# A change to a kernel

A Trainium2 kernel in Tile for eight cores. Each change is traced through the code before it is run; then its result is given, and at the end why.

## The inputs

From the reference program:

~~~python
D_MODEL = 1024
BATCH = 1
SEQ = 1024
DEPTH = 1
N_DIFF_HEADS = 4
DIFF_HEAD_DIM = 64
DIFF_WIDTH = N_DIFF_HEADS * 2 * DIFF_HEAD_DIM
N_MLA_HEADS = 4
MLA_NOPE_DIM = 128
MLA_ROPE_DIM = 64
MLA_QK_DIM = MLA_NOPE_DIM + MLA_ROPE_DIM
MLA_V_DIM = 128
MLA_Q_RANK = 384
MLA_KV_RANK = 256
MLA_WIDTH = N_MLA_HEADS * MLA_V_DIM
MIX_WIDTH = DIFF_WIDTH + MLA_WIDTH
IN_WIDTH = 3 * DIFF_WIDTH + MLA_Q_RANK + MLA_KV_RANK + MLA_ROPE_DIM
IN_SPLITS = [DIFF_WIDTH, 2 * DIFF_WIDTH, 3 * DIFF_WIDTH,
             3 * DIFF_WIDTH + MLA_Q_RANK, 3 * DIFF_WIDTH + MLA_Q_RANK + MLA_KV_RANK]
D_FF = -(-8 * D_MODEL // (3 * 256)) * 256
N_MOD = 6
Q_BLOCK = 128
ROPE_THETA = 10000.0
EPS = 1e-6
kernel_name = "hybrid_diffattn_mla_adaln_block"
_drawn_inputs = setup_float32
def setup_float32(seed: int = 0) -> dict:
    key = jax.random.key(0)
    ks = jax.random.split(key, 24)
    f32 = jnp.float32
    def w(k, fan_in, fan_out, mult=1.0):
        return jax.random.normal(k, (DEPTH, fan_in, fan_out), f32) * (fan_in ** -0.5) * mult
    def gain(k, n):
        return 1.0 + 0.1 * jax.random.normal(k, (DEPTH, n), f32)
    gate_offset = jnp.repeat(jnp.array([0.0, 0.0, 1.0, 0.0, 0.0, 1.0], f32), D_MODEL)
    return {
        "x": jax.random.normal(ks[0], (BATCH, SEQ, D_MODEL), f32),
        "c": jax.random.normal(ks[1], (BATCH, D_MODEL), f32),
        "w_ada": w(ks[2], D_MODEL, N_MOD * D_MODEL, 0.1),
        "b_ada": 0.02 * jax.random.normal(ks[3], (DEPTH, N_MOD * D_MODEL), f32) + gate_offset[None],
        "g_mix": gain(ks[4], D_MODEL),
        "w_in": w(ks[5], D_MODEL, IN_WIDTH),
        "lambda_q1": 0.1 * jax.random.normal(ks[6], (DEPTH, DIFF_HEAD_DIM), f32),
        "lambda_k1": 0.1 * jax.random.normal(ks[7], (DEPTH, DIFF_HEAD_DIM), f32),
        "lambda_q2": 0.1 * jax.random.normal(ks[8], (DEPTH, DIFF_HEAD_DIM), f32),
        "lambda_k2": 0.1 * jax.random.normal(ks[9], (DEPTH, DIFF_HEAD_DIM), f32),
        "g_diff_out": gain(ks[10], 2 * DIFF_HEAD_DIM),
        "g_q_lat": gain(ks[11], MLA_Q_RANK),
        "w_q_up": w(ks[12], MLA_Q_RANK, N_MLA_HEADS * MLA_QK_DIM),
        "g_kv_lat": gain(ks[13], MLA_KV_RANK),
        "w_kv_up": w(ks[14], MLA_KV_RANK, N_MLA_HEADS * (MLA_NOPE_DIM + MLA_V_DIM)),
        "w_out": w(ks[15], MIX_WIDTH, D_MODEL),
        "g_ffn": gain(ks[16], D_MODEL),
        "w_ffn_gate": w(ks[17], D_MODEL, D_FF),
        "w_ffn_up": w(ks[18], D_MODEL, D_FF),
        "w_ffn_down": w(ks[19], D_FF, D_MODEL),
        "g_final": 1.0 + 0.1 * jax.random.normal(ks[20], (D_MODEL,), f32),
    }
def setup_float32(seed=0):
    import zlib
    import numpy as np
    out = dict(_drawn_inputs(seed))
    spreads = {}
    factors = {'lambda_q1': 200.0,
     'lambda_k2': 200.0,
     'g_q_lat': 6.939,
     'g_kv_lat': 4.117,
     'lambda_k1': 8.0}
    for name, (base, spread) in spreads.items():
        noise = np.random.default_rng([zlib.crc32(name.encode()), seed]).standard_normal(out[name].shape)
        drawn = base * np.exp(spread * noise) if base else spread * noise
        out[name] = __import__('jax').numpy.asarray(drawn.astype(out[name].dtype))
    for name, factor in factors.items():
        out[name] = (out[name] * factor).astype(out[name].dtype)
    return out
def setup_inputs():
    return {k: jnp.asarray(v).astype(jnp.bfloat16) for k, v in setup_float32(0).items()}
~~~

## The kernel

This version passes the check below. Lines that stand in the diff are not repeated here, as marked.

~~~python
import contextlib
import ml_dtypes
import numpy as np
from concourse import bass, mybir
F32 = mybir.dt.float32
BF = mybir.dt.bfloat16
HF = mybir.dt.float16
ACT = mybir.ActivationFunctionType
ALU = mybir.AluOpType
AX = mybir.AxisListType
P = 128
S = 1024
D = 1024
DFF = 2816
EPS = 1e-6
LAM0 = 0.2
NEG = -1e30
MLA_SCALE = 192 ** -0.5
G8 = [list(range(8))]
def input_shard_spec():
    allc = ("core_a", "core_b", "hbm")
    return {
        "x": (None, allc, None),
        "w_ada": (None, None, allc),
        "b_ada": (None, allc),
        "w_q_up": (None, None, ("core_a", "core_b")),
        "w_kv_up": (None, None, ("core_a", "core_b")),
    }
def const_tables():
    pos = np.arange(S)
    inv = 10000.0 ** (-np.arange(0, 64, 2, dtype=np.float64) / 64)
    ang = pos[:, None] * inv[None, :]
    cos, sin = np.cos(ang), np.sin(ang)
    q = np.arange(P)
    big = np.zeros((8, P, 1024), np.float64)
    for r in range(8):
        par, h = r % 2, r // 2
        own = np.concatenate([np.arange(P) + P * (2 * j + par) for j in range(4)])
        big[r, 0:32, 0:512] = cos[own].T
        big[r, 32:64, 0:512] = cos[own].T
        big[r, 64:96, 0:512] = -sin[own].T
        big[r, 96:128, 0:512] = sin[own].T
        big[r, :, 0:512] *= MLA_SCALE
        diag = np.where(q[:, None] >= q[None, :], 0.0, NEG)
        big[r, :, 512:640] = diag if par == 0 else 0.0
        big[r, :, 640:768] = NEG if par == 0 else diag
        tok = np.arange(P) + P * r
        big[r, :, 768:800] = cos[tok]
        big[r, :, 800:832] = cos[tok]
        big[r, :, 832:864] = -sin[tok]
        big[r, :, 864:896] = sin[tok]
        big[r, :, 896:1024] = np.eye(P)
    kp = np.zeros((8, 2, S), np.float64)
    for r in range(8):
        slope = 2.0 ** (-2.0 * (r // 2 + 1))
        kp[r, 0] = slope * (pos // 8 * 8)
        kp[r, 1] = slope * (pos % 8)
    return big.astype(ml_dtypes.bfloat16), kp.astype(ml_dtypes.bfloat16)
def kernel(tc, ins, outs):
    with contextlib.ExitStack() as st:
        st.enter_context(tc.manual_schedule(engines={mybir.EngineType.PE, mybir.EngineType.Activation, mybir.EngineType.DVE, mybir.EngineType.SP}))
        body(tc, ins, outs, st)
def body(tc, ins, outs, st):
    nc = tc.nc
    out = outs[0]
    V, A, G, PE, SP = nc.vector, nc.scalar, nc.gpsimd, nc.tensor, nc.sync
    big_np, kp_np = const_tables()
    big_d = nc.inline_tensor(big_np, name="tab_big")
    kp_d = nc.inline_tensor(kp_np, name="tab_kp")
    pid = nc.partition_id()
    par = pid % 2
    w_in = ins["w_in"][0]
    cp = st.enter_context(tc.sbuf_pool(name="cp", bufs=1))
    wk = st.enter_context(tc.sbuf_pool(name="wk", bufs=2))
    pp = st.enter_context(tc.sbuf_pool(name="pp", bufs=4))
    w1 = st.enter_context(tc.sbuf_pool(name="w1", bufs=1))
    ps = st.enter_context(tc.psum_pool(name="ps", bufs=4))
    pb = st.enter_context(tc.psum_pool(name="pb", bufs=2))
    ar = st.enter_context(tc.sbuf_pool(name="ar", bufs=1))
    AOFF, BOFF, COFF, DOFF = 0, 48128, 48128 + 45056, 48128 + 45056 + 32768
    boff = [BOFF]
    def btile(shape, dt, name):
        n = int(np.prod(shape[1:])) * (4 if dt == F32 else 2)
        t = ar.tile(shape, dt, name=name, offset=boff[0])
        boff[0] += (n + 31) // 32 * 32
        assert boff[0] <= COFF, (name, boff[0])
        return t
# ... lines 88 to 94 stand in the diff
    r0 = 0
    rowof = {}
    def load_row(key, n, eng):
        nonlocal r0
        rowof[key] = (r0, r0 + n)
        eng.dma_start(out=rows[r0:r0 + n, :], in_=ins[key][0].rearrange("(k p) -> k p", p=P))
        r0 += n
    big = cp.tile([P, 1024], BF, name="big")
# ... lines 103 to 109 stand in the diff
    NR = r0
    kp = btile([P, S], BF, "kp")
    G.memset(kp[:], 0.0)
    CS, mask = big[:, 0:512], big[:, 512:768]
    kcos, ksin, ident = big[:, 768:832], big[:, 832:896], big[:, 896:1024]
    lq = cp.tile([P, 4, 64], BF, name="lq")
    for i, key in enumerate(("lambda_q1", "lambda_k1", "lambda_q2", "lambda_k2")):
        G.dma_start(out=lq[:, i, :], in_=ins[key][0:1, :].broadcast_to([P, 64]))
    A.dma_start(out=kp[0:2, :], in_=kp_d[bass.ds(pid, 1), :, :].rearrange("o p f -> (o p) f"))
    A.dma_start(out=big[:, 0:512], in_=big_d[bass.ds(pid, 1), :, 0:512].rearrange("o p f -> (o p) f"))
    def spdma(out_, in_, after=None):
        i = SP.dma_start(out=out_, in_=in_)
        if after is not None:
            tc.add_manual_dep(i.ins, after.ins.name, mybir.DependencyInfo(mybir.DependencyClass.Sync, mybir.DependencyReason.DATA), reason="load gate")
    wada = ar.tile([P, 8, 768], BF, name="wada", offset=0)
# ... lines 125 to 135 stand in the diff
    wd = {}
    for i, nm in enumerate("kqv"):
        wd[nm] = ar.tile([P, 8, 512], BF, name="wd" + nm, offset=23552 + 8192 * i)
    wo = ar.tile([P, 8, D], BF, name="wo", offset=DOFF)
    gfin = cp.tile([P, D], BF, name="gfin")
    wg_src = ins["w_ffn_gate"][0].rearrange("(k p) n -> p k n", p=P)
    wu_src = ins["w_ffn_up"][0].rearrange("(k p) n -> p k n", p=P)
    wdn_src = ins["w_ffn_down"][0].rearrange("(k p) n -> p k n", p=P)
    FC = [(i, min(i + 512, DFF)) for i in range(0, DFF, 512)]
    wg, wu, wdn = {}, {}, {}
    def load_gu(i, which="gu", after=None):
        a, b = FC[i]
        off = (COFF if i in (0, 1, 4, 5) else BOFF) + 16384 * (i % 2)
        for w, nm, src, o in ((wg, "g", wg_src, 0), (wu, "u", wu_src, 8192)):
            if nm in which:
                w[i] = ar.tile([P, 8, 512], BF, name="w%s%d" % (nm, i), offset=off + o)
                spdma(w[i][:, :, 0:b - a], src[:, :, a:b], after)
                after = None
    def load_dn(i, after=None):
        e = min(4 * i + 4, 22)
        wdn[i] = ar.tile([P, e - 4 * i, D], BF, name="wdn%d" % i, offset=8192 * i)
# ... lines 157 to 162 stand in the diff
    epst = cp.tile([P, 1], F32, name="epst")
    V.memset(epst[:], EPS)
    qz = []
    for s in range(2):
        q_ = btile([P, 4, P], BF, "qz%d" % s)
        V.memset(q_[64 * (1 - s):64 * (2 - s), :, :], 0.0)
        qz.append(q_)
# ... lines 170 to 178 stand in the diff
        r = wk.tile([P, n], F32, name="rs" + nm)
        A.activation(r[:], t[:], ACT.Exp, scale=-0.5)
        return r
    ce = cp.tile([P, 8], F32, name="ce")
    A.activation(ce[:], c_sb[:], ACT.Exp, scale=-1.0)
    V.tensor_scalar(ce[:], ce[:], 1.0, None, op0=ALU.add)
# ... lines 185 to 191 stand in the diff
    def colsof(key):
        a, b = rowof[key]
        return cols[:, a:b]
    junk = w1.tile([P, D], BF, name="junk")
    msx = wk.tile([P, 1], F32, name="msx")
    A.activation(junk[:], x_sb[:], ACT.Square, scale=D ** -0.5, accum_out=msx[:])
    rx = rstd_of(msx[:], 1, "x", epst[:])
    xn = w1.tile([P, D], HF, name="xn")
    V.tensor_scalar(xn[:], x_sb[:], rx[:], None, op0=ALU.mult)
    mp = bank()
    for j in range(6):
# ... lines 203 to 211 stand in the diff
    spdma(wqp[:, :, 0:64], wq_src[:, :, 128:192])
# ... lines 213 to 219 stand in the diff
    af = cp.tile([P, 8], F32, name="af")
    def transpose_mod(src, hT, scale_cols, shift_cols, mid):
        bs = []
        for g in range(2):
            b = bank()
            for k in range(4):
                kk = 4 * g + k
                PE.matmul(b[:, k * P:(k + 1) * P], lhsT=src[:, kk * P:(kk + 1) * P], rhs=ident, start=True, stop=True)
            bs.append(b)
        mid()
        for k in (0, 4, 1, 5, 2, 6, 3, 7):
            b = bs[k // 4]
            sc, sh = scale_cols[:, k:k + 1], shift_cols[:, k:k + 1]
            sl = slice((k % 4) * P, (k % 4 + 1) * P)
            if k < 4:
                V.tensor_scalar(hT[:, k, :], b[:, sl], sc, sh, op0=ALU.mult, op1=ALU.add)
            else:
                A.activation(hT[:, k, :], b[:, sl], ACT.Identity, scale=sc, bias=sh)
# ... lines 238 to 286 stand in the diff
    V.reduce_sum(ls[:], lp[:], axis=AX.X)
    le = cp.tile([P, 2], F32, name="le")
    A.activation(le[:], ls[:], ACT.Exp)
    lam = cp.tile([P, 8], F32, name="lam")
    V.scalar_tensor_tensor(lam[:, 0:1], in0=le[:, 0:1], scalar=LAM0, in1=le[:, 1:2], op0=ALU.add, op1=ALU.subtract)
    V.tensor_scalar(lam[:, 1:2], lam[:, 0:1], -1.0, 1.0, op0=ALU.mult, op1=ALU.max)
    V.tensor_tensor(lam[:, 2:3], lam[:, 1:2], lam[:, 0:1], op=ALU.max)
    V.reciprocal(lam[:, 3:4], lam[:, 2:3])
    V.scalar_tensor_tensor(lam[:, 4:5], in0=lam[:, 0:1], scalar=-1.0, in1=lam[:, 3:4], op0=ALU.mult, op1=ALU.mult)
    V.scalar_tensor_tensor(lam[:, 5:6], in0=lam[:, 3:4], scalar=EPS, in1=lam[:, 3:4], op0=ALU.mult, op1=ALU.mult)
    rs, nls, epsd = lam[:, 3:4], lam[:, 4:5], lam[:, 5:6]
# ... lines 298 to 314 stand in the diff
        b = bank()
        for t in range(2):
            PE.matmul(b[:], lhsT=wkv[:, t, 0:128], rhs=lat_all[:, 4 * hf:4 * hf + 4, 3 + t, :], start=t == 0, stop=t == 1)
        A.copy(knT[:, hf * 512:(hf + 1) * 512], b[:])
    qlo = btile([P, 4, 3, P], HF, "qlo")
    la_v = lat_all[:].rearrange("p (j two) t c -> p two j (t c)", two=2)
    V.tensor_copy(qlo[:].rearrange("p j t c -> p j (t c)"), la_v[:, bass.ds(par, 1), :, 0:384].rearrange("p o j f -> p (o j) f"))
    qnT = btile([P, 512], HF, "qnT")
    b = bank()
    for t in range(3):
        PE.matmul(b[:], lhsT=wqn[:, t, :], rhs=qlo[:, :, t, :], start=t == 0, stop=t == 2)
    V.tensor_scalar(qnT[:], b[:], MLA_SCALE, None, op0=ALU.mult)
    qpT = btile([P, 512], HF, "qpT")
    b = bank()
    for t in range(3):
        PE.matmul(b[:], lhsT=wqp[:, t, :], rhs=qlo[:, :, t, :], start=t == 0, stop=t == 2)
    V.tensor_tensor(qpT[:], b[:], CS, op=ALU.mult)
    vm = btile([P, 8, P], BF, "vm")
    def mla_values(g):
        b = bank()
        for bb in range(4):
            for t in range(2):
                PE.matmul(b[:, bb * P:(bb + 1) * P], lhsT=lat_all[:, 4 * g + bb, 3 + t, :], rhs=wkv[:, t, 128:256], start=t == 0, stop=t == 1)
        A.copy(vm[:, 4 * g:4 * g + 4, :].rearrange("p a b -> p (a b)"), b[:])
    def diff_values():
        b = bank()
        for k in range(8):
# ... lines 342 to 483 stand in the diff
        A.activation(junk[:, sl], x2[:, sl], ACT.Square, scale=D ** -0.5, accum_out=ms2[:, hf:hf + 1])
    V.tensor_tensor(ms2[:, 0:1], ms2[:, 0:1], ms2[:, 1:2], op=ALU.add)
    r2 = rstd_of(ms2[:, 0:1], 1, "f", epst[:])
    A.preload_act_table_set("silu_and_others")
# ... lines 488 to 493 stand in the diff
    load_gu(5)
    load_dn(5)
    act = cp.tile([P, 22, P], BF, name="act")
    for c, (a, e) in enumerate(FC):
        n = (e - a) // P
        bg, bu = bank(), bank()
        for w, b in ((wg[c], bg), (wu[c], bu)):
            for i in range(n):
                for m, k in enumerate(KO):
                    PE.matmul(b[:, i * P:(i + 1) * P], lhsT=w[:, k, i * P:(i + 1) * P], rhs=h2T[:, k, :], start=m == 0, stop=m == 7)
        sg = wk.tile([P, 512], F32, name="sg")
        A.activation(sg[:, 0:n * P], bg[:, 0:n * P], ACT.Silu)
        V.tensor_tensor(act[:, a // P:a // P + n, :].rearrange("p a b -> p (a b)"), sg[:, 0:n * P], bu[:, 0:n * P], op=ALU.mult)
    A.preload_act_table_set("natural_log_exp_and_others")
    ms = wk.tile([P, 2], F32, name="msz")
    for hf in range(2):
        yb = bank()
        sl = slice(hf * 512, (hf + 1) * 512)
        for t in range(22):
            PE.matmul(yb[:], lhsT=act[:, t, :], rhs=wdn[t // 4][:, t % 4, sl], start=t == 0, stop=t == 21)
        y = wk.tile([P, 512], F32, name="sg")
        V.tensor_tensor(y[:], yb[:], gbc["f"][:, sl], op=ALU.mult)
        V.tensor_tensor(x2[:, sl], x2[:, sl], y[:], op=ALU.add)
        junk = w1.tile([P, D], BF, name="junk")
        A.activation(junk[:, sl], x2[:, sl], ACT.Square, scale=D ** -0.5, accum_out=ms[:, hf:hf + 1])
    V.tensor_tensor(ms[:, 0:1], ms[:, 0:1], ms[:, 1:2], op=ALU.add)
    r = rstd_of(ms[:, 0:1], 1, "z", epst[:])
    omine = cp.tile([P, 4, 256], BF, name="omine")
    V.scalar_tensor_tensor(omine[:].rearrange("p a b -> p (a b)"), in0=x2[:], scalar=r[:], in1=gfin[:], op0=ALU.mult, op1=ALU.mult)
    out_v = out[0].rearrange("(r p) f -> p r f", p=P)
    NCH = 4
    chunks = [ar.tile([P, 8, 256], BF, name="oc%d" % i, offset=DOFF + 4096 * i) for i in range(NCH)]
    with tc.collective(replica_groups=G8, shared_outs=[c_[:] for c_ in chunks], sems=NCH) as cc:
        for i in range(NCH):
            inc = cc.remote_dma_broadcast_einops(chunks[i][:], omine[:, i, :], remote_sem=cc.sems[i], repeat="R p f -> S p R f")
        for i in range(NCH):
            cc.wait_inc(cc.sems[i], inc, acquire=[chunks[i][:]])
    for i in range(NCH):
        SP.dma_start(out=out_v[:, :, i * 256:(i + 1) * 256], in_=chunks[i][:])
~~~

## The check

Each version is built for the chip and then run in the instruction-level simulator with its race detector on. The run must end, and the outputs must be finite and agree with the reference within bounds. A version can fail by a data race, a semaphore race, a deadlock, NaN or inf, wrong values, a read of memory that it has not written, or a refusal by the build. The simulator fills memory that was never written with NaN and refuses most reads of bytes that still belong to an earlier tile. Tile gives a tile its slot at its first write; tiles of one tag take their slots in the order in which the code first writes them, while other ready work may be reordered; a deadlock over slots is found when the kernel is built.

## Change 1, to the kernel above

~~~diff
--- before.py
+++ after.py
@@ -88,7 +88,6 @@
     def bank():
         return ps.tile([P, 512], F32, name="bank")
     c_sb = cp.tile([P, 8], BF, name="c_sb")
-    A.dma_start(out=c_sb[:], in_=ins["c"][0].rearrange("(p k) -> p k", k=8))
     A.preload_act_table_set("natural_log_exp_and_others")
     rows = cp.tile([P, P], BF, name="rows")
     V.memset(rows[:], 0.0)
@@ -103,7 +102,7 @@
     A.dma_start(out=big[:, 512:1024], in_=big_d[bass.ds(pid, 1), :, 512:1024].rearrange("o p f -> (o p) f"))
     load_row("b_ada", 6, A)
     load_row("g_mix", 8, A)
-    load_row("g_ffn", 8, A)
+    load_row("g_ffn", 8, G)
     load_row("g_q_lat", 3, G)
     load_row("g_kv_lat", 2, G)
     load_row("g_diff_out", 1, G)
@@ -125,11 +124,13 @@
     wada_src = ins["w_ada"][0].rearrange("(p k) n -> p k n", k=8)
     x_sb = cp.tile([P, D], BF, name="x_sb")
     spdma(wada[:, 0:4, :], wada_src[:, 0:4, :])
+    spdma(c_sb[:], ins["c"][0].rearrange("(p k) -> p k", k=8))
+    spdma(wada[:, 4:8, :], wada_src[:, 4:8, :])
     spdma(x_sb[:], ins["x"][0])
-    spdma(wada[:, 4:8, :], wada_src[:, 4:8, :])
     wl = ar.tile([P, 8, 704], BF, name="wl", offset=12288)
     wl_src = w_in[:, 1536:2240].rearrange("(k p) n -> p k n", p=P)
-    spdma(wl[:, 0:4, :], wl_src[:, 0:4, :])
+    for k in (0, 4, 2):
+        spdma(wl[:, k:k + 2, :], wl_src[:, k:k + 2, :])
     wqn = cp.tile([P, 3, P], BF, name="wqn")
     wqp = cp.tile([P, 3, P], BF, name="wqp")
     wkv = cp.tile([P, 2, 256], BF, name="wkv")
@@ -157,6 +158,8 @@
         spdma(wdn[i][:], wdn_src[:, 4 * i:e, :], after)
     ones = cp.tile([P, P], BF, name="ones")
     V.memset(ones[:], 1.0)
+    zer = cp.tile([P, 512], BF, name="zer")
+    V.memset(zer[:], 0.0)
     ones2 = cp.tile([P, P], BF, name="ones2")
     V.memset(ones2[:], 0.0)
     V.memset(ones2[0:2, :], 1.0)
@@ -170,9 +173,9 @@
     mod_all = cp.tile([P, 8, 6], F32, name="mod_all")
     lat_all = btile([P, 8, 6, P], HF, "lat_all")
     dall = btile([P, 8, 384], BF, "dall")
-    oall = cp.tile([P, 8, 2, P], BF, name="oall")
+    oall = [cp.tile([P, 8, P], BF, name="oall%d" % a) for a in range(2)]
     ccs = contextlib.ExitStack()
-    cc = ccs.enter_context(tc.collective(replica_groups=G8, shared_outs=[mod_all[:], lat_all[:], dall[:], oall[:]], sems=4))
+    cc = ccs.enter_context(tc.collective(replica_groups=G8, shared_outs=[mod_all[:], lat_all[:], dall[:], oall[0][:], oall[1][:]], sems=5))
     def rstd_of(ms, n, nm, bias):
         t = wk.tile([P, n], F32, name="ln" + nm)
         A.activation(t[:], ms, ACT.Ln, bias=bias)
@@ -185,7 +188,11 @@
     V.reciprocal(ce[:], ce[:])
     cs = cp.tile([P, 8], BF, name="cs")
     V.tensor_mul(cs[:], c_sb[:], ce[:])
+    def warm(t, n):
+        for _ in range(n):
+            PE.matmul(t[:, 0:512], lhsT=ones2[:], rhs=zer[:], start=True, stop=True)
     rp = bank()
+    warm(rp, 14)
     PE.matmul(rp[:, 0:NR], lhsT=rows[0:NR, :], rhs=ident[0:NR, 0:NR], start=True, stop=True)
     cols = cp.tile([P, NR], F32, name="cols")
     V.tensor_copy(cols[:], rp[:, 0:NR])
@@ -203,9 +210,9 @@
         for k in range(8):
             PE.matmul(mp[:, j:j + 1], lhsT=wada[:, k, j * P:(j + 1) * P], rhs=cs[:, k:k + 1], start=k == 0, stop=k == 7)
     mod_loc = cp.tile([P, 6], F32, name="mod_loc")
-    V.tensor_tensor(mod_loc[:], mp[:, 0:6], colsof("b_ada"), op=ALU.add)
+    g1 = V.tensor_tensor(mod_loc[:], mp[:, 0:6], colsof("b_ada"), op=ALU.add)
     inc = cc.remote_dma_broadcast_einops(mod_all[:], mod_loc[:], remote_sem=cc.sems[0], repeat="R p f -> S p R f")
-    spdma(wl[:, 4:8, :], wl_src[:, 4:8, :], cc.last_trigger)
+    spdma(wl[:, 6:8, :], wl_src[:, 6:8, :], g1)
     spdma(wd["k"][:], w_in[:, 512:1024].rearrange("(k p) n -> p k n", p=P))
     wq_src = ins["w_q_up"][0].rearrange("(k p) n -> p k n", p=P)
     spdma(wqn[:], wq_src[:, :, 0:128])
@@ -213,7 +220,8 @@
     spdma(wqp[:, :, 64:96], wq_src[:, :, 160:192])
     spdma(wqp[:, :, 96:128], wq_src[:, :, 128:160])
     spdma(wkv[:], ins["w_kv_up"][0].rearrange("(k p) n -> p k n", p=P))
-    spdma(wd["q"][:], w_in[:, 0:512].rearrange("(k p) n -> p k n", p=P))
+    wdq_src = w_in[:, 0:512].rearrange("(k p) n -> p k n", p=P)
+    spdma(wd["q"][:, 0:4, :], wdq_src[:, 0:4, :])
     cc.wait_inc(cc.sems[0], inc, acquire=[mod_all[:]])
     mod = mod_all[:].rearrange("p r j -> p (r j)")
     am = cp.tile([P, 8], F32, name="am")
@@ -238,49 +246,8 @@
     hT = cp.tile([P, 8, P], HF, name="hT")
     transpose_mod(xn, hT, am[:], mod[:, 0:8], lambda: V.scalar_tensor_tensor(am[:], in0=mod[:, 8:16], scalar=1.0, in1=colsof("g_mix"), op0=ALU.add, op1=ALU.mult))
     KO = (0, 4, 1, 5, 2, 6, 3, 7)
-    la, lb = bank(), bank()
-    for n, k in enumerate(KO):
-        PE.matmul(la[:, 0:384], lhsT=hT[:, k, :], rhs=wl[:, k, 0:384], start=n == 0, stop=n == 7)
-        PE.matmul(lb[:, 0:320], lhsT=hT[:, k, :], rhs=wl[:, k, 384:704], start=n == 0, stop=n == 7)
-    msl = cp.tile([P, 2], F32, name="msl")
-    A.activation(junk[:, 0:384], la[:, 0:384], ACT.Square, scale=384 ** -0.5, accum_out=msl[:, 0:1])
-    A.activation(junk[:, 384:640], lb[:, 0:256], ACT.Square, scale=256 ** -0.5, accum_out=msl[:, 1:2])
-    rl = rstd_of(msl[:], 2, "l", epst[:])
-    latn = btile([P, 6, P], HF, "latn")
-    kr = cp.tile([P, 2, 64], F32, name="kr")
-    V.tensor_tensor(kr[:, 0, :], lb[:, 256:320], kcos, op=ALU.mult)
-    V.tensor_tensor(kr[:, 1, 0:32], lb[:, 288:320], ksin[:, 0:32], op=ALU.mult)
-    V.tensor_tensor(kr[:, 1, 32:64], lb[:, 256:288], ksin[:, 32:64], op=ALU.mult)
-    V.tensor_tensor(latn[:, 5, 0:64], kr[:, 0, :], kr[:, 1, :], op=ALU.add)
-    V.tensor_tensor(latn[:, 5, 64:128], kr[:, 0, :], kr[:, 1, :], op=ALU.add)
-    V.tensor_scalar(latn[:, 0:3, :].rearrange("p a b -> p (a b)"), la[:, 0:384], rl[:, 0:1], None, op0=ALU.mult)
-    A.activation(latn[:, 3:5, :].rearrange("p a b -> p (a b)"), lb[:, 0:256], ACT.Identity, scale=rl[:, 1:2])
-    latT = btile([P, 6, P], HF, "latT")
     gl = cp.tile([P, 6], F32, name="gl")
     V.tensor_copy(gl[:, 0:5], cols[:, rowof["g_q_lat"][0]:rowof["g_kv_lat"][1]])
-    bt = [bank(), bank()]
-    for t in (0, 1, 2, 5, 3, 4):
-        PE.matmul(bt[t // 3][:, (t % 3) * P:(t % 3 + 1) * P], lhsT=latn[:, t, :], rhs=ident, start=True, stop=True)
-    for t in range(3):
-        V.tensor_scalar(latT[:, t, :], bt[0][:, t * P:(t + 1) * P], gl[:, t:t + 1], None, op0=ALU.mult)
-    A.copy(latT[:, 5, :], bt[1][:, 2 * P:3 * P])
-    for t in (3, 4):
-        A.activation(latT[:, t, :], bt[1][:, (t - 3) * P:(t - 2) * P], ACT.Copy, scale=gl[:, t:t + 1])
-    inc_l = cc.remote_dma_broadcast_einops(lat_all[:], latT[:], remote_sem=cc.sems[1], repeat="R p t c -> S p R t c")
-    spdma(wd["v"][:], w_in[:, 1024:1536].rearrange("(k p) n -> p k n", p=P), cc.last_trigger)
-    load_gu(0, "g")
-    send = btile([P, 8, 384], BF, "send")
-    sendv = send[:].rearrange("p (h two) c -> p h two c", two=2)
-    def proj(nm, c0):
-        b = bank()
-        for h in range(4):
-            for k in range(8):
-                PE.matmul(b[:, h * P:(h + 1) * P], lhsT=wd[nm][:, k, h * P:(h + 1) * P], rhs=hT[:, k, :], start=k == 0, stop=k == 7)
-        bv = b[:].rearrange("p (h c) -> p h c", h=4)
-        sc = 0.125 if nm == "q" else 1.0
-        V.tensor_scalar(sendv[:, :, 0, c0:c0 + P], bv, sc, None, op0=ALU.mult)
-        A.activation(sendv[:, :, 1, c0:c0 + P], bv, ACT.Copy, scale=sc)
-    proj("k", 0)
     lp = cp.tile([P, 2, 64], F32, name="lp")
     V.tensor_mul(lp[:], lq[:, 0:4:2, :], lq[:, 1:4:2, :])
     ls = cp.tile([P, 2], F32, name="ls")
@@ -298,17 +265,61 @@
     gd = cp.tile([P, 1], F32, name="gd")
     V.tensor_scalar(gd[:], colsof("g_diff_out"), 1.0 - LAM0, None, op0=ALU.mult)
     V.scalar_tensor_tensor(af[:], in0=mod[:, 32:40], scalar=1.0, in1=colsof("g_ffn"), op0=ALU.add, op1=ALU.mult)
-    gbc = {}
+    gbc, dgs = {}, {}
     for nm, c0 in (("a", 16), ("f", 40)):
-        g_ = cp.tile([P, D], BF, name="gbc" + nm)
-        dg = w1.tile([P, 8, P], BF, name="junk")
-        V.tensor_tensor(dg[:], ident.unsqueeze(1).to_broadcast([P, 8, P]), mod[:, c0:c0 + 8].unsqueeze(2).to_broadcast([P, 8, P]), op=ALU.mult)
+        dgs[nm] = w1.tile([P, 8, P], BF, name="dg" + nm)
+        V.tensor_tensor(dgs[nm][:], ident.unsqueeze(1).to_broadcast([P, 8, P]), mod[:, c0:c0 + 8].unsqueeze(2).to_broadcast([P, 8, P]), op=ALU.mult)
+    la, lb = bank(), bank()
+    for n, k in enumerate(KO):
+        PE.matmul(la[:, 0:384], lhsT=hT[:, k, :], rhs=wl[:, k, 0:384], start=n == 0, stop=n == 7)
+    for n, k in enumerate(KO):
+        PE.matmul(lb[:, 0:320], lhsT=hT[:, k, :], rhs=wl[:, k, 384:704], start=n == 0, stop=n == 7)
+    msl = cp.tile([P, 2], F32, name="msl")
+    A.activation(junk[:, 0:384], la[:, 0:384], ACT.Square, scale=384 ** -0.5, accum_out=msl[:, 0:1])
+    A.activation(junk[:, 384:640], lb[:, 0:256], ACT.Square, scale=256 ** -0.5, accum_out=msl[:, 1:2])
+    rl = rstd_of(msl[:], 2, "l", epst[:])
+    latn = btile([P, 6, P], HF, "latn")
+    kr = cp.tile([P, 2, 64], F32, name="kr")
+    V.tensor_tensor(kr[:, 0, :], lb[:, 256:320], kcos, op=ALU.mult)
+    V.tensor_tensor(kr[:, 1, 0:32], lb[:, 288:320], ksin[:, 0:32], op=ALU.mult)
+    V.tensor_tensor(kr[:, 1, 32:64], lb[:, 256:288], ksin[:, 32:64], op=ALU.mult)
+    V.tensor_tensor(latn[:, 5, 0:64], kr[:, 0, :], kr[:, 1, :], op=ALU.add)
+    V.tensor_tensor(latn[:, 5, 64:128], kr[:, 0, :], kr[:, 1, :], op=ALU.add)
+    V.tensor_scalar(latn[:, 0:3, :].rearrange("p a b -> p (a b)"), la[:, 0:384], rl[:, 0:1], None, op0=ALU.mult)
+    A.activation(latn[:, 3:5, :].rearrange("p a b -> p (a b)"), lb[:, 0:256], ACT.Identity, scale=rl[:, 1:2])
+    latT = btile([P, 6, P], HF, "latT")
+    for nm in "af":
+        b = pb.tile([P, S], F32, name="Sp")
         for hf in range(2):
-            b = bank()
-            PE.matmul(b[:], lhsT=ones[:], rhs=dg[:, 4 * hf:4 * hf + 4, :], start=True, stop=True)
-            A.copy(g_[:, hf * 512:(hf + 1) * 512], b[:])
-        gbc[nm] = g_
-    proj("q", 256)
+            PE.matmul(b[:, hf * 512:(hf + 1) * 512], lhsT=ones[:], rhs=dgs[nm][:, 4 * hf:4 * hf + 4, :], start=True, stop=True)
+        dgs[nm] = b
+    bt = [bank(), bank()]
+    for t in (0, 1, 2, 5, 3, 4):
+        PE.matmul(bt[t // 3][:, (t % 3) * P:(t % 3 + 1) * P], lhsT=latn[:, t, :], rhs=ident, start=True, stop=True)
+    for t in range(3):
+        V.tensor_scalar(latT[:, t, :], bt[0][:, t * P:(t + 1) * P], gl[:, t:t + 1], None, op0=ALU.mult)
+    A.copy(latT[:, 5, :], bt[1][:, 2 * P:3 * P])
+    for t in (3, 4):
+        g2 = A.activation(latT[:, t, :], bt[1][:, (t - 3) * P:(t - 2) * P], ACT.Copy, scale=gl[:, t:t + 1])
+    inc_l = cc.remote_dma_broadcast_einops(lat_all[:], latT[:], remote_sem=cc.sems[1], repeat="R p t c -> S p R t c")
+    spdma(wd["q"][:, 4:8, :], wdq_src[:, 4:8, :], g2)
+    spdma(wd["v"][:], w_in[:, 1024:1536].rearrange("(k p) n -> p k n", p=P))
+    load_gu(0, "g")
+    send = btile([P, 8, 384], BF, "send")
+    sendv = send[:].rearrange("p (h two) c -> p h two c", two=2)
+    def proj(nm, c0):
+        b = bank()
+        for h in range(4):
+            for k in range(8):
+                PE.matmul(b[:, h * P:(h + 1) * P], lhsT=wd[nm][:, k, h * P:(h + 1) * P], rhs=hT[:, k, :], start=k == 0, stop=k == 7)
+        bv = b[:].rearrange("p (h c) -> p h c", h=4)
+        sc = 0.125 if nm == "q" else 1.0
+        V.tensor_scalar(sendv[:, :, 0, c0:c0 + P], bv, sc, None, op0=ALU.mult)
+        A.activation(sendv[:, :, 1, c0:c0 + P], bv, ACT.Copy, scale=sc)
+    proj("k", 0)
+    for nm in "af":
+        gbc[nm] = cp.tile([P, D], BF, name="gbc" + nm)
+        A.copy(gbc[nm][:], dgs[nm][:])
     cc.wait_inc(cc.sems[1], inc_l, acquire=[lat_all[:]])
     knT = btile([P, S], HF, "knT")
     for hf in range(2):
@@ -342,142 +353,174 @@
             PE.matmul(b[:], lhsT=hT[:, k, :], rhs=wd["v"][:, k, :], start=k == 0, stop=k == 7)
         bv = b[:].rearrange("p (h c) -> p h c", h=4)
         V.tensor_copy(sendv[:, :, 0, P:2 * P], bv)
-        A.copy(sendv[:, :, 1, P:2 * P], bv)
+        g3 = A.copy(sendv[:, :, 1, P:2 * P], bv)
         inc_d = cc.remote_dma_broadcast_einops(dall[:], send[:], remote_sem=cc.sems[2], rearrange="R p S c -> S p R c")
-        load_gu(0, "u", cc.last_trigger)
+        load_gu(0, "u", g3)
         spdma(wo[:], ins["w_out"][0].rearrange("(k p) n -> p k n", p=P))
         load_gu(1)
         load_dn(0)
         load_dn(1)
         cc.wait_inc(cc.sems[2], inc_d, acquire=[dall[:]])
-    osend = cp.tile([P, 4, 2, 2, P], BF, name="osend")
+    osend = [cp.tile([P, 4, 2, P], BF, name="osend%d" % a) for a in range(2)]
     def halves(W):
         return [(a, min(a + 512, W)) for a in range(0, W, 512)]
-    def scores(kind, j, s=0):
-        W = 256 * (j + 1)
-        Sp = pb.tile([P, S], F32, name="Sp")
-        for a, e in halves(W):
-            last = e == W
-            if kind == "m":
-                PE.matmul(Sp[:, a:e], lhsT=qnT[:, j * P:(j + 1) * P], rhs=knT[:, a:e], start=True, stop=False)
-                PE.matmul(Sp[:, a:e], lhsT=qpT[:, j * P:(j + 1) * P], rhs=lat_all[:, a // P:e // P, 5, :], start=False, stop=not last)
+    class Map:
+        def __init__(self, kind, j, s=0):
+            self.kind, self.j, self.s, self.W = kind, j, s, 256 * (j + 1)
+        def score(self):
+            j, W = self.j, self.W
+            self.Sp = Sp = pb.tile([P, S], F32, name="Sp")
+            for a, e in halves(W):
+                last = e == W
+                if self.kind == "m":
+                    PE.matmul(Sp[:, a:e], lhsT=qnT[:, j * P:(j + 1) * P], rhs=knT[:, a:e], start=True, stop=False)
+                    PE.matmul(Sp[:, a:e], lhsT=qpT[:, j * P:(j + 1) * P], rhs=lat_all[:, a // P:e // P, 5, :], start=False, stop=not last)
+                else:
+                    PE.matmul(Sp[:, a:e], lhsT=ones2[:], rhs=kp[:, a:e], start=True, stop=False)
+                    PE.matmul(Sp[:, a:e], lhsT=qz[self.s][:, j, :], rhs=dall[:, a // P:e // P, 0:128], start=False, stop=not last)
+                if last:
+                    PE.matmul(Sp[:, W - 256:W], lhsT=ident, rhs=mask, start=False, stop=True)
+            self.nm = pp.tile([P, 1], F32, name="nmax")
+            V.reduce_max(self.nm[:], Sp[:, 0:W], axis=AX.X, negate=True)
+        def exp(self):
+            self.l = pp.tile([P, 1], F32, name="lsum")
+            self.Pt = pp.tile([P, S], BF, name="Pt")
+            A.activation(self.Pt[:, 0:self.W], self.Sp[:, 0:self.W], ACT.Exp, bias=self.nm[:], accum_out=self.l[:])
+        def diag(self):
+            r = pp.tile([P, 1], F32, name="rcp")
+            V.reciprocal(r[:], self.l[:])
+            self.Dg = pp.tile([P, P], BF, name="Dg")
+            if self.kind == "m":
+                V.tensor_scalar(self.Dg[:], ident, r[:], None, op0=ALU.mult)
             else:
-                PE.matmul(Sp[:, a:e], lhsT=ones2[:], rhs=kp[:, a:e], start=True, stop=False)
-                PE.matmul(Sp[:, a:e], lhsT=qz[s][:, j, :], rhs=dall[:, a // P:e // P, 0:128], start=False, stop=not last)
-            if last:
-                PE.matmul(Sp[:, W - 256:W], lhsT=ident, rhs=mask, start=False, stop=True)
-        nm_ = pp.tile([P, 1], F32, name="nmax")
-        V.reduce_max(nm_[:], Sp[:, 0:W], axis=AX.X, negate=True)
-        l = pp.tile([P, 1], F32, name="lsum")
-        Pt = pp.tile([P, S], BF, name="Pt")
-        A.activation(Pt[:, 0:W], Sp[:, 0:W], ACT.Exp, bias=nm_[:], accum_out=l[:])
-        return Pt, l
-    def diag(l, f):
-        r = pp.tile([P, 1], F32, name="rcp")
-        V.reciprocal(r[:], l[:])
-        Dg = pp.tile([P, P], BF, name="Dg")
-        if f is None:
-            V.tensor_scalar(Dg[:], ident, r[:], None, op0=ALU.mult)
-        else:
-            V.tensor_scalar(Dg[:], ident, r[:], f, op0=ALU.mult, op1=ALU.mult)
-        return Dg
-    def pv(j, srcs, vfn):
-        nb = 2 * (j + 1)
-        PT = wk.tile([P, 8, P], BF, name="PT")
-        for g in range(0, nb, 4):
-            n = min(4, nb - g)
-            b = bank()
-            for i in range(n):
-                for s, (Pt, Dg) in enumerate(srcs):
-                    PE.matmul(b[:, i * P:(i + 1) * P], lhsT=Pt[:, (g + i) * P:(g + i + 1) * P], rhs=Dg[:], start=s == 0, stop=s == len(srcs) - 1)
-            dst = PT[:, g:g + n, :].rearrange("p a b -> p (a b)")
-            if g == 0:
-                A.copy(dst, b[:, 0:n * P])
-            else:
-                V.tensor_copy(dst, b[:, 0:n * P])
-        o = bank()
-        for i in range(nb):
-            PE.matmul(o[:, 0:P], lhsT=vfn(i), rhs=PT[:, i, :], start=i == 0, stop=i == nb - 1)
-        return o
+                V.tensor_scalar(self.Dg[:], ident, r[:], rs if self.s == 0 else nls, op0=ALU.mult, op1=ALU.mult)
     def dup(ap):
         return ap.unsqueeze(1).to_broadcast([P, 2, P])
-    class MlaUnit:
-        def __init__(self, j):
-            self.j = j
-        def A(self):
-            self.p = scores("m", self.j)
-        def B(self):
-            Pt, l = self.p
-            self.o = pv(self.j, [(Pt, diag(l, None))], lambda i: vm[:, i, :])
-        def C(self):
-            V.tensor_copy(osend[:, self.j, :, 1, :], dup(self.o[:, 0:P]))
-    class DiffUnit:
-        def __init__(self, j):
-            self.j = j
-        def A(self):
-            self.p = [scores("d", self.j, s) for s in range(2)]
-        def B(self):
-            self.o = pv(self.j, [(self.p[s][0], diag(self.p[s][1], rs if s == 0 else nls)) for s in range(2)], lambda i: dall[:, i, 128:256])
-        def C(self):
-            sq = wk.tile([P, P], BF, name="sq")
-            A.activation(sq[:], self.o[:, 0:P], ACT.Square, scale=P ** -0.5)
-            ss = bank()
-            PE.matmul(ss[:, 0:P], lhsT=ones[:], rhs=sq[:], start=True, stop=True)
-            r = rstd_of(ss[:, 0:P], P, "o", epsd)
-            V.scalar_tensor_tensor(osend[:, self.j, :, 0, :], in0=dup(self.o[:, 0:P]), scalar=gd[:], in1=dup(r[:]), op0=ALU.mult, op1=ALU.mult)
-    m3, m2, m1, m0 = [MlaUnit(j) for j in (3, 2, 1, 0)]
-    d3, d2, d1, d0 = [DiffUnit(j) for j in (3, 2, 1, 0)]
-    m3.A()
+    class Unit:
+        def __init__(self, maps):
+            self.maps, self.j, self.kind = maps, maps[0].j, maps[0].kind
+        def transpose(self):
+            nb = 2 * (self.j + 1)
+            self.PT = wk.tile([P, 8, P], BF, name="PT")
+            for g in range(0, nb, 4):
+                n = min(4, nb - g)
+                b = bank()
+                for i in range(n):
+                    for s, m in enumerate(self.maps):
+                        PE.matmul(b[:, i * P:(i + 1) * P], lhsT=m.Pt[:, (g + i) * P:(g + i + 1) * P], rhs=m.Dg[:], start=s == 0, stop=s == len(self.maps) - 1)
+                dst = self.PT[:, g:g + n, :].rearrange("p a b -> p (a b)")
+                if g == 0:
+                    A.copy(dst, b[:, 0:n * P])
+                else:
+                    V.tensor_copy(dst, b[:, 0:n * P])
+        def values(self):
+            nb = 2 * (self.j + 1)
+            self.o = bank()
+            for i in range(nb):
+                v = vm[:, i, :] if self.kind == "m" else dall[:, i, 128:256]
+                PE.matmul(self.o[:, 0:P], lhsT=v, rhs=self.PT[:, i, :], start=i == 0, stop=i == nb - 1)
+            if self.kind == "m":
+                return V.tensor_copy(osend[0][:, self.j, :, :], dup(self.o[:, 0:P]))
+            self.sq = wk.tile([P, P], BF, name="sq")
+            A.activation(self.sq[:], self.o[:, 0:P], ACT.Square, scale=P ** -0.5)
+        def norm(self):
+            PE.matmul(self.o[:, P:2 * P], lhsT=ones[:], rhs=self.sq[:], start=True, stop=True)
+            r = rstd_of(self.o[:, P:2 * P], P, "o", epsd)
+            return V.scalar_tensor_tensor(osend[1][:, self.j, :, :], in0=dup(self.o[:, 0:P]), scalar=gd[:], in1=dup(r[:]), op0=ALU.mult, op1=ALU.mult)
+    m3, m2, m1, m0 = [Map("m", j) for j in (3, 2, 1, 0)]
+    (d3a, d3b), (d2a, d2b), (d1a, d1b), (d0a, d0b) = [[Map("d", j, s) for s in range(2)] for j in (3, 2, 1, 0)]
+    M3, M2, M1, M0 = [Unit([m]) for m in (m3, m2, m1, m0)]
+    D3, D2, D1, D0 = Unit([d3a, d3b]), Unit([d2a, d2b]), Unit([d1a, d1b]), Unit([d0a, d0b])
+    m3.score()
     mla_values(0)
-    m2.A()
+    m3.exp()
+    m2.score()
     mla_values(1)
+    m2.exp()
+    proj("q", 256)
     diff_values()
-    m3.B()
-    m1.A()
-    m3.C()
-    m2.B()
-    m0.A()
-    m2.C()
+    m3.diag()
+    m1.score()
+    M3.transpose()
+    m1.exp()
+    m2.diag()
+    m0.score()
+    M2.transpose()
+    m0.exp()
+    M3.values()
     dv_ = dall[:].rearrange("p (j two) c -> p two j c", two=2)
     for s in range(2):
         V.tensor_copy(qz[s][64 * s:64 * (s + 1), :, :], dv_[64 * s:64 * (s + 1), bass.ds(par, 1), :, 256:384].rearrange("p o j c -> p (o j) c"))
-    m1.B()
-    d3.A()
-    m1.C()
-    m0.B()
-    m0.C()
-    d2.A()
-    d3.B()
-    d1.A()
-    d3.C()
-    d2.B()
-    d0.A()
-    d2.C()
-    d1.B()
-    d0.B()
-    d1.C()
-    d0.C()
-    inc = cc.remote_dma_broadcast_einops(oall[:], osend[:].rearrange("p j two a c -> p (j two) a c"), remote_sem=cc.sems[3], rearrange="R p S a c -> S p R a c")
+    m1.diag()
+    d3a.score()
+    M1.transpose()
+    d3a.exp()
+    M2.values()
+    m0.diag()
+    d3b.score()
+    M0.transpose()
+    d3b.exp()
+    M1.values()
+    d3a.diag()
+    d2a.score()
+    g5 = M0.values()
+    inc_m = cc.remote_dma_broadcast_einops(oall[0][:], osend[0][:].rearrange("p j two c -> p (j two) c"), remote_sem=cc.sems[3], rearrange="R p S c -> S p R c")
+    d3b.diag()
+    D3.transpose()
+    d2a.exp()
+    d2b.score()
+    d2b.exp()
+    D3.values()
+    d2a.diag()
+    d1a.score()
+    d2b.diag()
+    D2.transpose()
+    d1a.exp()
+    D3.norm()
+    d1b.score()
+    d1b.exp()
+    D2.values()
+    d1a.diag()
+    d0a.score()
+    d1b.diag()
+    D1.transpose()
+    d0a.exp()
+    D2.norm()
+    d0b.score()
+    d0b.exp()
+    D1.values()
+    d0a.diag()
+    d0b.diag()
+    D0.transpose()
+    D1.norm()
+    D0.values()
+    D0.norm()
+    inc = cc.remote_dma_broadcast_einops(oall[1][:], osend[1][:].rearrange("p j two c -> p (j two) c"), remote_sem=cc.sems[4], rearrange="R p S c -> S p R c")
     load_gu(2, "gu", cc.last_trigger)
     load_gu(3)
     spdma(gfin[:], ins["g_final"].rearrange("(o f) -> o f", o=1).broadcast_to([P, D]))
     load_dn(2)
     load_dn(3)
-    cc.wait_inc(cc.sems[3], inc, acquire=[oall[:]])
+    cc.wait_inc(cc.sems[3], inc_m, acquire=[oall[0][:]])
+    cc.wait_inc(cc.sems[4], inc, acquire=[oall[1][:]])
     ccs.close()
-    osel = cp.tile([P, 4, 2, P], BF, name="osel")
-    ov = oall[:].rearrange("p (h two) a c -> p two h (a c)", two=2)
-    V.tensor_copy(osel[:].rearrange("p h a c -> p h (a c)"), ov[:, bass.ds(par, 1), :, :].rearrange("p o h c -> p (o h) c"))
+    osel = [cp.tile([P, 4, P], BF, name="osel%d" % a) for a in range(2)]
+    def select(a):
+        ov = oall[a][:].rearrange("p (h two) c -> p two h c", two=2)
+        V.tensor_copy(osel[a][:], ov[:, bass.ds(par, 1), :, :].rearrange("p o h c -> p (o h) c"))
     x2 = cp.tile([P, D], F32, name="x2")
     ms2 = wk.tile([P, 2], F32, name="ms2")
+    ob = [bank(), bank()]
+    select(0)
     for hf in range(2):
-        b = bank()
+        for h in range(4):
+            PE.matmul(ob[hf][:], lhsT=osel[0][:, h, :], rhs=wo[:, 4 + h, hf * 512:(hf + 1) * 512], start=h == 0, stop=False)
+    select(1)
+    for hf in range(2):
+        b = ob[hf]
         sl = slice(hf * 512, (hf + 1) * 512)
-        n = 0
-        for a in range(2):
-            for h in range(4):
-                PE.matmul(b[:], lhsT=osel[:, h, a, :], rhs=wo[:, a * 4 + h, sl], start=n == 0, stop=n == 7)
-                n += 1
+        for h in range(4):
+            PE.matmul(b[:], lhsT=osel[1][:, h, :], rhs=wo[:, h, sl], start=False, stop=h == 3)
         V.tensor_tensor(x2[:, sl], b[:], gbc["a"][:, sl], op=ALU.mult)
         V.tensor_tensor(x2[:, sl], x2[:, sl], x_sb[:, sl], op=ALU.add)
         junk = w1.tile([P, D], BF, name="junk")
@@ -488,6 +531,7 @@
     xn2 = w1.tile([P, D], BF, name="xn")
     V.tensor_scalar(xn2[:], x2[:], r2[:], None, op0=ALU.mult)
     h2T = cp.tile([P, 8, P], BF, name="h2T")
+    warm(pb.tile([P, S], F32, name="Sp"), 8)
     transpose_mod(xn2, h2T, af[:], mod[:, 24:32], lambda: None)
     load_gu(4)
     load_dn(4)
~~~

### Trace

1. Hunks in order.
   - The `c_sb` load moves from the A queue to SP, and `g_ffn` rows move to G.
   - The `wada`, `x_sb` and `wl` loads are reordered.
   - `zer` (1 KiB) is added.
   - `oall` becomes two tiles, and the collective gets `sems=5`.
   - `warm` adds 14 matmuls on `rp`.
   - Load gates become `g1`, `g2`, `g3`; `wd["q"]` loads in halves.
   - The latent block moves below the lambda block.
   - `dg` leaves tag "junk" for "dga"/"dgf", and its products go to two `Sp` tiles.
   - `proj("q")` moves later.
   - Attention is split into `Map` and `Unit`; `osend`, `oall` and `osel` are split in two.
   - The output projection accumulates in two banks `ob`.
   - 8 warm matmuls run on an `Sp` tile.

2. Early loads. Is `c_sb` written before `A.activation(ce[:], c_sb[:]...)`? `spdma(c_sb[:], ...)` is traced earlier under the same tile, so Tile orders the read. `load_row` keeps its call order, so `rowof` is unchanged. The `wl` rows loaded are 0-1, 4-5, 2-3, then 6-7 behind `g1`: all eight. `wada` is 8·768·2 = 12288 bytes at offset 0 and `wl` starts at 12288, so they only touch.

3. Gates. Does dropping `cc.last_trigger` remove a needed order? `g1`, `g2` and `g3` are the last DVE or ACT writers before each broadcast, and the gated loads write `wl[6:8]`, `wd["q"][4:8]` and `wu[0]`, none of which is a broadcast source. The gates only pace SP. `g2` does not depend on `wd["q"]`, and `proj("q")`, which reads it, is traced after `g2`. `g3` follows `proj("q")` and waits for nothing queued behind `load_gu(0, "u", g3)`. No cycle.

4. `warm`. `ones2` and `zer` are memset above the call. Fourteen start/stop matmuls write `rp[:, 0:512]`; the real one then restarts `rp[:, 0:NR]`. The Trainium skill says a first matmul in a group clears the bits and overwrites, so `cols` is clean. The later `Sp` tile is written and never read.

5. Reordered modulation block. `dgs["a"]` and `dgs["f"]` read `mod` and `ident`, both ready. The two `Sp` tiles of 1024 fp32 each hold two 512-wide matmuls, one per bank. `A.copy(gbc[nm][:], dgs[nm][:])` releases both before `m3.score()` takes a slot. `junk` now stays one tile through the `la`/`lb` squares; its next tile of that tag comes at `x2`. PSUM stays 4 + 2·2 = 8 banks.

6. `Sp`, two slots, in score order: m3, m2, m1, m0, d3a, d3b, d2a, d2b, d1a, d1b, d0a, d0b. m1 needs `m3.exp()`, written before it. d3b needs `m0.exp()`, before it. d2a needs `d3a.exp()`, before it; d2b needs `d3b.exp()`; the last, d0b, needs `d1b.exp()`. Each release precedes its need.

7. `Pt` and `Dg`, four slots. d3a's `Pt` needs `M3.transpose()`, before it; d2b needs `M0.transpose()`, before; d1a needs `D3.transpose()`; d0a and d0b need `D2.transpose()`. `Dg` of d1a likewise needs D3's transpose, which is earlier. `lsum` of d2b needs `m0.diag()`, which comes before `M0.transpose()`. `nmax` is freed at each exp.

8. `PT` and `sq`, two slots. M1's `PT` needs `M3.values()`, before; M0 needs M2's; D3 needs M1's; D2 needs M0's; D1 needs D3's; D0 needs D2's. D1's `sq` needs `D3.norm()`, D0's needs `D2.norm()`, both before.

9. Banks, four slots, with `o` held until norm. From `D3.values()`: o3, two for D2's transpose (nb = 6), o2, then D1's transpose wants a free slot; the `PT` copies that free D2's transpose slots already stand ahead. Next D1.o, D0's transpose and D0.o want slots freed by the `PT` copies, `D3.norm()` or `D2.norm()`, all of which stand ahead. No loop of waits.

10. Does the `norm` matmul damage `o`? It writes `self.o[:, P:2 * P]` with start, clearing bits across the bank, but the value group is finished and data are kept. The final DVE op has one PSUM tensor input, `dup(self.o...)`; `r` is SBUF, so it is legal.

11. Query path. `proj("q", 256)` precedes `diff_values()`, which sends `send` with columns 0:384 filled. The `qz` copies follow the wait on `dall`, and precede `d3a.score()`.

12. Collectives. The MLA send uses `sems[3]` and the diff send `sems[4]`: separate counters, separate sources and destinations, each with its own `wait_inc`. The closing collective also starts several broadcasts before waiting. `osend[0]` is complete after `M0.values()`, and later writes hit `osend[1]`. `g5` is unused.

13. Output weights. Formerly `a = 0` was diff with `wo[0:4]` and `a = 1` MLA with `wo[4:8]`. Now `osel[0]` is MLA with `wo[:, 4 + h]` and `osel[1]` diff with `wo[:, h]`: the same pairs. Each `ob` bank has one start, at `h == 0` of the first half, and one stop. `transpose_mod` then needs two banks; four exist.

14. Space. Growth is 1024 + 4096 = 5120 bytes. Printed tiles, one reservation per tag:
   - `ar` to 142336.
   - `cp` about 42976.
   - `wk` about 11456.
   - `pp` 9600.
   - `w1` 8192.

   The sum is about 214560, against about 212992 usable (the Trainium skill gives roughly 208 KiB). On permanent reservations that is about 1.5 KiB over. If slots come from a free pool as tiles are first written, the peak is lower: `rows`, `hT`, `wqn`, `kr` and `lp` die before `act`, `h2T` and `omine` are written. The printed lines do not show which rule these pools follow, nor the exact scratch. This stays an open build risk, not a shown failure.

15. Weighing. No ordering, slot, accumulation, index or operand fault was found. The riskiest new access is the norm matmul into the live `o` bank, closed by the finished group and by start clearing bits rather than data. The remaining doubt is a refusal for space. The forecast is a pass, with H as the alternative.

Verdict before the run: it passes the check (chance of passing: 69 in 100).

### Result

The version was refused by the build.

~~~text
ValueError: Not enough space for pool "ar" with 139 kb per partition, max_allocated=0 in MemoryType.SB. There was 137.3125 kb per partition left
Pool allocated at kernel.py:91
~~~

## Trying a fix

Step 14 found this overrun. Pool "ar" asks 139 kb (142336 bytes) where 137.3125 kb (140608) is left: 1728 bytes short. "dga" and "dgf" added 4096. Placed inside "ar" at DOFF, idle until `wo` loads, they cost nothing and `w1` falls back to 4096.

~~~diff
--- before.py
+++ after.py
@@ -268,5 +268,5 @@
     gbc, dgs = {}, {}
     for nm, c0 in (("a", 16), ("f", 40)):
-        dgs[nm] = w1.tile([P, 8, P], BF, name="dg" + nm)
+        dgs[nm] = ar.tile([P, 8, P], BF, name="dg" + nm, offset=DOFF + (0 if nm == "a" else 2048))
         V.tensor_tensor(dgs[nm][:], ident.unsqueeze(1).to_broadcast([P, 8, P]), mod[:, c0:c0 + 8].unsqueeze(2).to_broadcast([P, 8, P]), op=ALU.mult)
     la, lb = bank(), bank()
~~~

Freeing 4096 bytes leaves 2368 spare after `ar`. The two tiles occupy DOFF to DOFF + 4096, touch no `btile` or weight chunk, and are last read by matmuls traced before the load of `wo`, which Tile makes wait; `chunks` come later still. The new risk is that overlap. The larger one is an ordering or slot fault hidden by the build refusal. Chance of passing: 80 in 100.

The patched version passed the check.

The run confirms that the reservations now fit and that no race, deadlock or wrong value lay behind the refusal; the patched version was not run on a chip. The patch cures the shortage and keeps the whole change. The load of `wo` gains a wait on the matmuls that read `dgs`, but `g3` already holds it behind them. Tag "xn" for "dgf" alone would free 2048 bytes, enough by count.

## Why change 1 failed

The rule comes from the message: "ar" is placed whole, in what the standing reservations of the other SBUF pools leave. Before the change `dg` shared the slot of tag "junk" and `zer` did not exist, so about 3392 bytes were spare. The growth of 5120 bytes passed that margin; the splits of `osend`, `oall` and `osel` added nothing.

On a chip. The build refuses this version, so no program exists and nothing reaches a chip.

The trace in hindsight. Step 14 went wrong in its weighing and not in its sum. It found an overrun of 1568 bytes and then set it aside: "If slots come from a free pool as tiles are first written, the peak is lower". The early death of `rows`, `hT` or `kr` was given weight without a check. Each of these names is its own tag in a `bufs=1` pool, tags do not share slots, and the arena is laid out by fixed offsets, so the sum of reservations was the deciding figure.

A recount of the printed tiles gives the same 72224 bytes outside `ar`. The remaining 160 bytes of the shortfall are not explained by the printed lines. Step 15 then ranked a counted overflow below a pass. Steps 6 to 9, on slots and banks, hold in the patched version, which passed.

To carry over. When a change adds a tag placed without `offset=`, for a new tile or for a temporary that shared another tag, add its full slot times `bufs` to its pool, and sum all pools open at once as standing reservations. A computed overflow should not be discounted because some tiles die early.
